# A change to a kernel

A Trainium2 kernel in Tile. Each change is traced through the code before it is run; then its result is given, and at the end why.

## The inputs

From the reference program:

~~~python
D_MODEL = 1024
BATCH = 1
SEQ = 256
DEPTH = 2
GRID_W = 64
CTX_LEN = 256
N_MIXERS = 2
N_LRU_LAYERS = (DEPTH + N_MIXERS - 1) // N_MIXERS
N_ATTN_LAYERS = DEPTH // N_MIXERS
D_RNN = D_MODEL
N_LRU_BLOCKS = 8
LRU_BLOCK = D_RNN // N_LRU_BLOCKS
CONV_W = 4
LRU_C = 8.0
HEAD_DIM = 64
N_HEADS = D_MODEL // HEAD_DIM
N_KV_HEADS = 4
KV_GROUP = N_HEADS // N_KV_HEADS
ROPE_THETA = 10000.0
Q_BLOCK = 128
N_EXPERTS = 16
N_EXPERT_GROUPS = 4
EXPERTS_PER_GROUP = N_EXPERTS // N_EXPERT_GROUPS
TOP_K = 2
EXPERT_FF = 512
N_MOD = 6
EPS = 1e-6
kernel_name = "hybrid_rglru_gqa_grouped_moe_dit"
~~~

The reference program's inputs, by name, type and shape:

~~~text
x: float32 [1, 256, 1024]
c: float32 [1, 1024]
ctx: float32 [1, 256, 1024]
c_ctx: float32 [1024]
ada_w: float32 [2, 1024, 6144]
ada_b: float32 [2, 6144]
norm_mix_w: float32 [2, 1024]
norm_ffn_w: float32 [2, 1024]
lru_in_w: float32 [1, 1024, 2048]
lru_conv_w: float32 [1, 4, 1024]
lru_conv_b: float32 [1, 1024]
lru_gate_a_w: float32 [1, 2, 8, 128, 128]
lru_gate_a_b: float32 [1, 2, 1024]
lru_gate_x_w: float32 [1, 2, 8, 128, 128]
lru_gate_x_b: float32 [1, 2, 1024]
lru_lambda: float32 [1, 2, 1024]
lru_out_w: float32 [1, 1024, 1024]
attn_qkv_w: float32 [1, 1024, 1536]
attn_q_norm_w: float32 [1, 64]
attn_k_norm_w: float32 [1, 64]
attn_o_w: float32 [1, 1024, 1024]
router_w: float32 [1024, 16]
router_b: float32 [16]
moe_w1: float32 [2, 16, 1024, 512]
moe_w3: float32 [2, 16, 1024, 512]
moe_w2: float32 [2, 16, 512, 1024]
~~~

## The kernel

This version passes the check below. Parts that the changes do not touch are left out, as marked.

~~~python
from contextlib import ExitStack
import concourse.bass as bass
import concourse.tile as tile
from concourse import mybir
from concourse._compat import with_exitstack
F32 = mybir.dt.float32
BF16 = mybir.dt.bfloat16
I32 = mybir.dt.int32
AF = mybir.ActivationFunctionType
ALU = mybir.AluOpType
AX = mybir.AxisListType
ET = mybir.EngineType
D = 1024
NK = 8
E = 16
FF = 512
EPS = 1e-6
NW = 7
AHEAD = 4
FAR = 8192
EARLY = [[(0, 4), (0, 5)], [(0, 6), (0, 7)], [(0, 8), (0, 9)], [(1, 0), (1, 1)], [(1, 2), (1, 3)], [(1, 4), (1, 5)],
         [(1, 6), (1, 7)], [(1, 8)]]
LATE = [sum(EARLY[0:4], []), sum(EARLY[4:8], []) + [(0, 10), (0, 11)]]
FIRST = 3
ORDERS = [[0, 12, 1, 11, 2, 10, 3, 9, 4, 8, 5, 7, 6], [0, 6, 1, 7, 2, 8, 3, 9, 4, 10, 5, 11, 12]]
FILL0, FILL1, FILL2 = [9, 10, 11], [], []
C_ID, C_LT, C_IO, C_D2, C_D4 = 0, 128, 256, 512, 640
C_COS, C_SIN = 768, 896
C_LM = 1024
C_P = 1040
C_J = 1041
C_CG = 1044
C_E = 1108
C_KEY = 1124
C_RANK = 1140
C_N = 1172
@with_exitstack
def hybrid_kernel(ctx: ExitStack, tc: tile.TileContext, x, c, ctxt, c_ctx, ada_w, ada_b, norm_mix_w, norm_ffn_w,
# ... lines 39 to 42 left out
    PSUM = bass.MemoryType.PSUM
    cp = ctx.enter_context(tc.tile_pool(name="const", bufs=1))
    wp = ctx.enter_context(tc.tile_pool(name="weights", bufs=NW))
    banks = {}
    def open_banks(name):
        banks["ctx"] = ExitStack()
        banks["pool"] = banks["ctx"].enter_context(tc.tile_pool(name=name, bufs=8, space=PSUM))
    open_banks("psum0")
    dp = ctx.enter_context(tc.tile_pool(name="dram", bufs=1, space=bass.MemoryType.DRAM))
    def bank(name="bank"):
        return banks["pool"].tile([128, 512], F32, tag="bank", name=name)
    def show(name, ap):
        if dbg is not None and name in dbg:
            nc.gpsimd.dma_start(dbg[name], ap)
    jobs = []
    live = {}
    state = {"sent": 0}
    counts, wanted, issued = {}, {}, []
    def kview(w, n0, n1):
        return w[:, n0:n1].rearrange("(k p) f -> p k f", p=128)
    def add_job(key, parts):
        jobs.append((key, parts))
    def send():
        if state["sent"] >= len(jobs):
            return
        key, parts = jobs[state["sent"]]
        state["sent"] += 1
        t = wp.tile([128, 4096], F32, tag="w", name="w")
        kw = {}
        if key[0] in ("w1", "w2", "w3") and key[2] >= FIRST:
# ... lines 73 to 79 left out
        for lo, hi, src in parts:
# ... lines 81 to 87 left out
            for d1, s1 in pieces:
                ins = nc.sync.dma_start(d1, s1, **kw)
                if len(issued) >= AHEAD:
                    tc.add_manual_dep(ins.ins, issued[-AHEAD].ins.name, mybir.DependencyInfo(
                        mybir.DependencyClass.Sync, mybir.DependencyReason.DATA), reason="few loads in flight")
                issued.append(ins)
        live[key] = t
    def take(key):
        return live[key]
    def done(key):
        live.pop(key)
        send()
    def ada_job(i, n):
        add_job(("ada", i, n), [(0, 4096, kview(ada_w[i], n * 512, n * 512 + 512))])
# ... lines 102 to 116 left out
    def moe_jobs(i):
        for e in range(E):
            for name, w in (("w1", moe_w1), ("w3", moe_w3), ("w2", moe_w2)):
                if e < FIRST:
                    add_job((name, i, e), [(0, 4096, w[i, e].rearrange("(k p) f -> p k f", p=128))])
                else:
                    add_job((name, i, e), lambda r, w=w: w[i, bass.ds(r, 1)].rearrange("o (k p) f -> p (o k) f", p=128))
# ... lines 124 to 135 left out
    cst = cp.tile([128, C_N], F32, name="cst")
# ... lines 137 to 139 left out
    ip = init.enter_context(tc.tile_pool(name="init", bufs=1))
    crow = ip.tile([16, 128], F32, name="crow")
    nc.scalar.dma_start(crow[0:8, :], c_ctx.rearrange("(k p) -> k p", p=128))
    nc.scalar.dma_start(crow[8:16, :], c[0].rearrange("(k p) -> k p", p=128))
    xr = cp.tile([128, 4, D], F32, name="xr")
# ... lines 145 to 148 left out
    v1 = ip.tile([128, 128], F32, name="v1")
    v2 = ip.tile([128, 128], F32, name="v2")
    nc.gpsimd.memset(v2, 0.0)
    def rows(t, at, src):
        n = src.shape[0]
        nc.scalar.dma_start(t[at:at + n, :], src)
# ... lines 155 to 162 left out
    rw = cp.tile([128, NK, E], F32, name="rw")
    nc.scalar.dma_start(rw, router_w.rearrange("(k p) e -> p k e", p=128))
    rb = cp.tile([128, E], F32, name="rb")
    nc.scalar.dma_start(rb, router_b.unsqueeze(0).to_broadcast([128, E]))
    qkw = cp.tile([128, 2, 64], F32, name="qkw")
    nc.scalar.dma_start(qkw[:, 0, :], attn_q_norm_w.to_broadcast([128, 64]))
    nc.scalar.dma_start(qkw[:, 1, :], attn_k_norm_w.to_broadcast([128, 64]))
    eps = cp.tile([128, 1], F32, name="eps")
    nc.vector.memset(eps, EPS)
    pt = bank()
    nc.tensor.transpose(pt[:, 0:16], crow, ident[0:16, 0:16])
    st = cp.tile([128, NK, 32], F32, name="st")
# ... lines 175 to 177 left out
    pt = bank()
    nc.tensor.transpose(pt[:, 0:128], v1, ident)
    nc.tensor.transpose(pt[:, 128:256], v2, ident)
    vt = cp.tile([128, 256], F32, name="vt")
# ... lines 182 to 186 left out
    lt_b = cp.tile([128, 128], BF16, name="lt_b")
    nc.vector.tensor_copy(lt_b, cst[:, C_LT:C_LT + 128])
    io_b = cp.tile([128, 256], BF16, name="io_b")
    nc.vector.tensor_copy(io_b, cst[:, C_IO:C_IO + 256])
    dup_b = cp.tile([128, 256], BF16, name="dup_b")
    nc.vector.tensor_copy(dup_b, cst[:, C_D2:C_D2 + 256])
    ones_b = cp.tile([128, 128], BF16, name="ones_b")
    nc.vector.memset(ones_b, 1.0)
    adT = [cp.tile([128, 48, 2], F32, name=f"adT{i}") for i in range(2)]
    adx = ctx.enter_context(tc.tile_pool(name="adx", bufs=2))
    def ada(i, n):
        w = take(("ada", i, n)).rearrange("p (k f) -> p k f", k=NK)
        pa = bank()
# ... lines 200 to 204 left out
        ra = adx.tile([128, 512], F32, tag="ra", name="ra")
# ... lines 206 to 209 left out
        rs = adx.tile([128, 4, 2], F32, tag="rs", name="rs")
# ... lines 211 to 213 left out
    SH_M, SC_M, G_M, SH_F, SC_F, G_F = range(6)
    def vec(i, m):
        return adT[i][:, m * 8:m * 8 + 8, :]
    def scale_vec(i, m, gain0, name):
        t = cp.tile([128, NK, 2], F32, name=name)
        g = vt[:, gain0 + i * 8:gain0 + i * 8 + 8].unsqueeze(2).to_broadcast([128, NK, 2])
        nc.vector.scalar_tensor_tensor(t, vec(i, m), 1.0, g, ALU.add, ALU.mult)
        return t
    def spread(dst, v, j):
        for h in range(2):
            pb = bank()
            for k in range(4):
                nc.tensor.matmul(pb[:, k * 128:(k + 1) * 128], v[:, 4 * h + k, j:j + 1].to_broadcast([128, 128]),
                                 ident, start=True, stop=True)
            nc.scalar.activation(dst[:, h * 512:(h + 1) * 512], pb, AF.Copy)
    def rstds(pool, srcs, junk):
        n = len(srcs)
        ss = pool.tile([128, 4], F32, tag="ss", name="ss")
        for a, s in enumerate(srcs):
            nc.scalar.activation(junk, s, AF.Square, accum_out=ss[:, a:a + 1])
        nc.scalar.activation(ss[:, 0:n], ss[:, 0:n], AF.Sqrt, bias=eps, scale=1.0 / D)
        rr = pool.tile([128, 4], F32, tag="rr", name="rr")
        nc.vector.reciprocal(rr[:, 0:n], ss[:, 0:n])
        return rr
    def mixer_in(pool, i, hT):
        junk = pool.tile([128, D], F32, tag="junk", name="junk", bufs=1)
        rr = rstds(pool, [xr[:, a, :] for a in range(4)], junk)
        A = scale_vec(i, SC_M, 96, f"am{i}")
        B = vec(i, SH_M)
        for j in range(2):
            xn = pool.tile([128, 2, D], F32, tag="xn", name="xn")
# ... lines 245 to 255 left out
    class Router:
        def __init__(self, i, chunks, pool):
            self.i, self.chunks, self.pool = i, chunks, pool
            C = len(chunks)
            self.conds = sorted({a // 2 for a in chunks})
            self.hr = dp.tile([128 * C, D], F32, name=f"hr{i}")
            self.yr = dp.tile([256 * C, D], F32, name=f"yr{i}")
            self.lg = cp.tile([128, C, E], F32, name=f"lg{i}")
            self.gm, self.ab, self.bb = {}, {}, {}
            for j in self.conds:
                self.gm[j] = pool.tile([128, D], F32, name=f"gm{j}", bufs=1)
                self.ab[j] = pool.tile([128, D], F32, name=f"ab{j}", bufs=1)
                self.bb[j] = pool.tile([128, D], F32, name=f"bb{j}", bufs=1)
        def spreads(self):
            A = scale_vec(self.i, SC_F, 112, f"af{self.i}")
            for j in self.conds:
                spread(self.gm[j], vec(self.i, G_M), j)
                spread(self.ab[j], A, j)
                spread(self.bb[j], vec(self.i, SH_F), j)
        def residual(self, n, half, pb):
            a = self.chunks[n]
            sl = slice(half * 512, half * 512 + 512)
            t = self.pool.tile([128, 512], F32, tag="rt", name="rt")
            nc.vector.tensor_mul(t, pb, self.gm[a // 2][:, sl])
            nc.vector.tensor_add(xr[:, a, sl], xr[:, a, sl], t)
        def norm(self, n):
            q, a = self.pool, self.chunks[n]
            ss = q.tile([128, 1], F32, tag="ss", name="ss")
            junk = q.tile([128, D], BF16, tag="junk", name="junk", bufs=1)
# ... lines 285 to 287 left out
            h = q.tile([128, D], F32, tag="h", name="h")
# ... lines 289 to 294 left out
        def turn(self, n):
            h = self.h
            self.hT = hT = self.pool.tile([128, D], F32, tag="hT", name="hT", bufs=1)
            for s in range(2):
                pb = bank()
                for k in range(4):
                    kk = 4 * s + k
                    nc.tensor.transpose(pb[:, k * 128:(k + 1) * 128], h[:, kk * 128:(kk + 1) * 128], ident)
                if s == 0:
                    nc.scalar.activation(hT[:, 0:512], pb, AF.Copy)
                else:
                    nc.vector.tensor_copy(hT[:, 512:1024], pb)
        def logits(self, n):
            pl = bank()
            for k in range(NK):
                nc.tensor.matmul(pl[:, 0:E], self.hT[:, k * 128:(k + 1) * 128], rw[:, k, :], start=k == 0, stop=k == NK - 1)
            nc.vector.tensor_add(self.lg[:, n, :], pl[:, 0:E], rb)
    def project_out(R, src, key):
        w = [take((key, s)).rearrange("p (k f) -> p k f", k=4) for s in range(2)]
        C = len(R.chunks)
# ... lines 315 to 332 left out
    k8 = cp.tile([128, 16], F32, name="k8")
    k8n = cp.tile([128, 16], F32, name="k8n")
    k4 = cp.tile([128, 16], F32, name="k4")
    sw = cp.tile([128, 4, 16], F32, name="sw")
# ... lines 337 to 356 left out
    with tc.tile_pool(name="big0", bufs=1) as bp:
        hctx = ExitStack()
        hp = hctx.enter_context(tc.tile_pool(name="h0", bufs=1))
        hT = hp.tile([128, NK, 512], F32, name="hT")
        yT = bp.tile([128, NK, 512], F32, name="yT")
        with tc.tile_pool(name="n0", bufs=2) as n0:
            mixer_in(n0, 0, hT)
        show("hT0", hT)
        with tc.tile_pool(name="m0", bufs=1) as mp:
            upad = [mp.tile([128, 2, 260], F32, name=f"upad{a}") for a in range(2)]
            for a in range(2):
                nc.gpsimd.memset(upad[a], 0.0)
            def front(b):
# ... lines 370 to 378 left out
                uc = mp.tile([128, 512], F32, tag="uc", name="uc", bufs=2)
# ... lines 380 to 385 left out
            def gate_mm(b, uc):
                g = take("gates").rearrange("p (m d n e) -> p m d n e", m=2, d=2, n=8)
                r = {}
                for m in range(2):
                    for d in range(2):
                        pg = bank()
                        nc.tensor.matmul(pg, g[:, m, d, b, :], uc, start=True, stop=True)
                        t = mp.tile([128, 512], F32, tag=f"g{m}{d}", name=f"g{m}{d}")
# ... lines 394 to 399 left out
            def back(b, uc, r, pg):
                e = {}
                for d in range(2):
                    col = d * 8 + b
                    e[d] = mp.tile([128, 512], F32, tag=f"e{d}", name=f"e{d}")
                    nc.scalar.activation(e[d], r[0, d], AF.Exp, scale=k8n[:, col:col + 1])
                    nc.scalar.activation(r[0, d], r[0, d], AF.Tanh, scale=k4[:, col:col + 1])
                gl = mp.tile([128, 512], F32, tag="gl", name="gl")
# ... lines 408 to 411 left out
                for d in range(2):
# ... lines 413 to 415 left out
                    h = mp.tile([128, 512], F32, tag=f"h{d}", name=f"h{d}")
# ... lines 417 to 426 left out
            def gelu_mm(b):
                w = take(("ing", b // 4)).rearrange("p (k f) -> p k f", k=NK)
                cs = slice((b % 4) * 128, (b % 4) * 128 + 128)
                pg = bank()
                for k in range(NK):
                    nc.tensor.matmul(pg, w[:, k, cs], hT[:, k, :], start=k == 0, stop=k == NK - 1)
                if b % 4 == 3:
                    done(("ing", b // 4))
                return pg
# ... lines 436 to 448 left out
        with tc.tile_pool(name="o0", bufs=2) as op:
# ... lines 450 to 455 left out
    def moe(R, filler):
        with ExitStack() as ctx2:
            moe_(R, ctx2.enter_context(tc.tile_pool(name=f"route{R.i}", bufs=1)), filler)
    def moe_(R, rp, filler):
        i, chunks, conds, hr, yr, lg = R.i, R.chunks, R.conds, R.hr, R.yr, R.lg
        C = len(chunks)
        T = 128 * C
        gf = {j: rp.tile([128, D], F32, name=f"gf{j}") for j in conds}
        with tc.tile_pool(name=f"r{i}", bufs=1) as q:
# ... lines 465 to 467 left out
            def small(shape, name, dt=F32):
                return q.tile(shape, dt, name=name, bufs=1)
            G4 = C * 4
            mx = small([128, C], "mx")
            nc.vector.tensor_reduce(mx, lg, AX.X, ALU.max)
# ... lines 473 to 478 left out
            show(f"p{i}", p)
            ltm = cst[:, C_LM:C_LM + 16]
            def ranks(v, n, name):
                v3 = v.rearrange("p (n i) -> p n i", i=4)
                vj = v3.unsqueeze(2).to_broadcast([128, n, 4, 4])
                vi = v3.unsqueeze(3).to_broadcast([128, n, 4, 4])
                gt = small([128, n, 16], name + "g")
                eq = small([128, n, 16], name + "e")
                nc.vector.tensor_tensor(gt.rearrange("p n (i j) -> p n i j", i=4), vj, vi, ALU.is_gt)
                nc.vector.tensor_tensor(eq.rearrange("p n (i j) -> p n i j", i=4), vj, vi, ALU.is_equal)
                nc.vector.tensor_mul(eq, eq, ltm.unsqueeze(1).to_broadcast([128, n, 16]))
                nc.vector.tensor_add(gt, gt, eq)
                rk = small([128, n * 4], name + "r")
                nc.vector.tensor_reduce(rk, gt.rearrange("p n (i j) -> p (n i) j", i=4), AX.X, ALU.add)
                return rk
            pf = p.rearrange("p c e -> p (c e)")
            rk = ranks(pf, G4, "k1")
            m = small([128, C * E], "m")
            nc.vector.tensor_scalar(m, rk, 1.5, None, ALU.is_lt)
            pm = small([128, C * E], "pm")
            nc.vector.tensor_mul(pm, pf, m)
# ... lines 500 to 516 left out
            cn = rp.tile([128, E], I32, name="cn")
            nc.vector.tensor_copy(cn, pcn[:, 0:E])
            show(f"cn{i}", cn)
            ps1 = rp.tile([128, C * E], F32, name="ps1")
            nc.vector.scalar_tensor_tensor(ps1, pp[:, 0:C * E], 1.0, m, ALU.add, ALU.mult)
            nc.vector.tensor_mul(pm, pf, m)
            nc.vector.tensor_reduce(mx, pm.rearrange("p (c e) -> p c e", c=C), AX.X, ALU.add)
            nc.vector.reciprocal(mx, mx)
            gate = small([128, C, E], "gate")
            nc.vector.tensor_mul(gate, pm.rearrange("p (c e) -> p c e", c=C), mx.unsqueeze(2).to_broadcast([128, C, E]))
            V = rp.tile([128, C, E, 6], BF16, name="V")
            cg = cst[:, C_CG:C_CG + C * E].rearrange("p (c e) -> p c e", c=C)
            nc.vector.tensor_copy(V[:, :, :, 0], cst[:, C_P:C_P + 1].unsqueeze(2).to_broadcast([128, C, E]))
            nc.vector.tensor_copy(V[:, :, :, 1], cg)
            def values(lo, hi, rkv, gv):
                nc.vector.scalar_tensor_tensor(V[:, :, lo:hi, 2], rkv[:, :, lo:hi], float(C), cg[:, :, lo:hi],
                                               ALU.mult, ALU.add)
                for s in range(3):
                    nc.vector.tensor_copy(V[:, :, lo:hi, 3 + s], gv[:, :, lo:hi])
                    if s < 2:
                        nc.vector.tensor_sub(gv[:, :, lo:hi], gv[:, :, lo:hi], V[:, :, lo:hi, 3 + s])
            cnf = small([128, E], "cnf")
            nc.vector.tensor_copy(cnf, pcn[:, 0:E])
            key = small([128, E], "key")
            nc.vector.scalar_tensor_tensor(key, cnf, 16.0, cst[:, C_KEY:C_KEY + E], ALU.mult, ALU.add)
            pk = small([128, E, E], "pk")
            nc.vector.tensor_tensor(pk, key.unsqueeze(1).to_broadcast([128, E, E]),
                                    key.unsqueeze(2).to_broadcast([128, E, E]), ALU.is_gt)
            nc.vector.tensor_reduce(key, pk, AX.X, ALU.add)
            nc.vector.tensor_tensor(pk, key.unsqueeze(1).to_broadcast([128, E, E]),
                                    cst[:, C_RANK + 16 * i:C_RANK + 16 * i + 16].unsqueeze(2).to_broadcast([128, E, E]),
                                    ALU.is_equal)
            def placed(dst, src):
                nn = src.shape[1]
                t = small([128, C, E, E], "placed")
                nc.vector.tensor_mul(t[:, 0:nn], pk.unsqueeze(1).to_broadcast([128, nn, E, E]),
                                     src.unsqueeze(2).to_broadcast([128, nn, E, E]))
                nc.vector.tensor_reduce(dst, t[:, 0:nn], AX.X, ALU.add)
            cnk = rp.tile([128, E], I32, name="cnk")
            eok = rp.tile([128, E], I32, name="eok")
            ck = small([128, 1, E], "ck")
            for d, src in ((cnk, cnf), (eok, cst[:, C_E:C_E + E])):
                placed(ck, src.unsqueeze(1))
                nc.vector.tensor_copy(d, ck[:, 0])
            counts[i] = (cnk, eok)
            rkp = small([128, C, E], "rkp")
            gp = small([128, C, E], "gp")
            psp = rp.tile([128, C, E], F32, name="psp")
            ps1v = ps1.rearrange("p (c e) -> p c e", c=C)
            placed(psp, ps1v)
            placed(rkp, rk.rearrange("p (c e) -> p c e", c=C))
            placed(gp, gate)
            values(0, FIRST, rk.rearrange("p (c e) -> p c e", c=C), gate)
            values(FIRST, E, rkp, gp)
        work = ExitStack()
        wk = work.enter_context(tc.tile_pool(name=f"moe{i}", bufs=2))
        banks["ctx"].close()
        mp = work.enter_context(tc.tile_pool(name=f"psm{i}", bufs=2, space=PSUM))
        def mbank(tag, bufs):
            return mp.tile([128, 512], F32, tag=tag, name=tag, bufs=bufs)
        class Lists:
            def __init__(self, e, b0, nb, pool, tag):
                self.e, self.b0, self.nb, self.pool, self.tag = e, b0, nb, pool, tag
            def match(self):
                self.ohs = []
                w = 128 * self.nb
                for n in range(C):
                    oh = wk.tile([128, w], BF16, tag=f"oh{self.tag}", name="oh", bufs=C)
                    at = (ps1v if self.e < FIRST else psp)[:, n, self.e:self.e + 1]
                    if self.b0 == 0:
                        nc.vector.tensor_scalar(oh[:, 0:w], io_b[:, 0:w], at, None, ALU.is_equal)
                    else:
                        nc.vector.tensor_scalar(oh[:, 0:w], io_b[:, 0:w], 128.0 * self.b0, at, ALU.add, ALU.is_equal)
                    self.ohs.append(oh)
            def collect(self):
                self.pr = mbank("ls", 1)
                w = self.nb * 6
                for b in range(self.nb):
                    for n in range(C):
                        nc.tensor.matmul(self.pr[:, b * 6:b * 6 + 6], self.ohs[n][:, b * 128:(b + 1) * 128],
                                         V[:, n, self.e, :], start=n == 0, stop=n == C - 1)
                self.r1 = wk.tile([128, w], BF16, tag=f"r1{self.tag}", name="r1", bufs=2)
                nc.vector.tensor_copy(self.r1, self.pr[:, 0:w])
            def index(self):
                m, w, tag = self.nb, self.nb * 6, self.tag
                for v in range(2):
                    nc.tensor.matmul(self.pr[:, 64 + v * w:64 + (v + 1) * w], dup_b[:, v * 128:(v + 1) * 128], self.r1,
                                     start=True, stop=True)
                r = wk.tile([128, 3, m, 6], F32, tag=f"r{tag}", name="r", bufs=1)
                nc.vector.tensor_copy(r[:, 0].rearrange("p e c -> p (e c)"), self.r1)
                bufs = 1 if tag == "x" else E
                gi = self.pool.tile([128, m], I32, tag=f"gi{tag}", name="gi", bufs=bufs)
                f = wk.tile([128, 3, m], F32, tag=f"f{tag}", name="f", bufs=1)
                nc.vector.scalar_tensor_tensor(f[:, 0], r[:, 0, :, 1], 128.0, r[:, 0, :, 0], ALU.mult, ALU.add)
                nc.vector.tensor_scalar(gi, f[:, 0], float(FAR), None, ALU.add)
                nc.vector.tensor_copy(r[:, 1:3].rearrange("p v e c -> p (v e c)"), self.pr[:, 64:64 + 2 * w])
                yi = self.pool.tile([128, 3, m], I32, tag=f"yi{tag}", name="yi", bufs=bufs)
                nc.vector.scalar_tensor_tensor(f, r[:, :, :, 2], 128.0, r[:, :, :, 0], ALU.mult, ALU.add)
                for v in range(3):
                    nc.vector.tensor_scalar(yi[:, v], f[:, v], float(1 << v), cst[:, C_J + v:C_J + v + 1], ALU.mult, ALU.add)
                gt = self.pool.tile([128, 3, m], F32, tag=f"gt{tag}", name="gt", bufs=bufs)
                nc.vector.tensor_add(gt, r[:, :, :, 5], r[:, :, :, 4])
                nc.vector.tensor_add(gt, gt, r[:, :, :, 3])
                self.gi, self.yi, self.gt = gi, yi, gt
        NX = 3
        xg = [wk.tile([128, D], F32, name=f"xg{a}", bufs=1) for a in range(NX)]
        xh = wk.tile([128, D], F32, name="xh", bufs=1)
        for t in xg + [xh]:
            nc.gpsimd.memset(t, 0.0)
        def gather(dst, idx, rows=128):
            nc.gpsimd.indirect_dma_start(out=dst[0:rows, :], out_offset=None, in_=hr[:, :],
                                         in_offset=bass.IndirectOffsetOnAxis(ap=idx[0:rows, :], axis=0),
                                         bounds_check=T - 1, oob_is_err=False)
        def turn(src, hT, act=True):
            for s in range(2):
                pb = mbank("tp", 2)
                for k in range(4):
                    kk = 4 * s + k
                    nc.tensor.transpose(pb[:, k * 128:(k + 1) * 128], src[:, kk * 128:(kk + 1) * 128], ident)
                dst = hT[:, 4 * s:4 * s + 4, :].rearrange("p k t -> p (k t)")
                if act:
                    nc.scalar.activation(dst, pb, AF.Copy)
                else:
                    nc.vector.tensor_copy(dst, pb)
        def up(v, hT, W1, W3, s):
            G = 1 << v
            Tn = 128 // G
            fg = FF // G
            p1, p3 = mbank("up", 2), mbank("up", 2)
            for pw, W in ((p1, W1), (p3, W3)):
                for k in range(NK):
                    for g in range(G):
                        nc.tensor.matmul(pw[g * Tn:(g + 1) * Tn, 0:fg], hT[:, k, 0:Tn], W[:, k, g * fg:(g + 1) * fg],
                                         start=k == 0, stop=k == NK - 1, skip_group_check=True)
            nc.scalar.activation(s[:, 0:fg], p1[:, 0:fg], AF.Silu)
            nc.vector.tensor_mul(s[:, 0:fg], s[:, 0:fg], p3[:, 0:fg])
        def flip(v, s, aT):
            fg = FF >> v
            pa = mbank("pa", 1)
            for q in range(fg // 128):
                nc.tensor.transpose(pa[:, q * 128:(q + 1) * 128], s[:, q * 128:(q + 1) * 128], ident)
            nc.vector.tensor_copy(aT[:, 0:fg], pa[:, 0:fg])
        def down(v, aT, W2, ls, b):
            G = 1 << v
            Tn = 128 // G
            nq = 4 // G
            y = wk.tile([128, D], F32, tag="y", name="y", bufs=2)
            dg = D // G
            order = sorted(range(4), key=lambda f: (f % nq, f))
            for h in range(2 if G == 1 else 1):
                py = mbank("py", 2)
                wd = min(dg, 512)
                for z, f in enumerate(order):
                    g, q = divmod(f, nq)
                    for j in range(G):
                        nc.tensor.matmul(py[j * Tn:(j + 1) * Tn, 0:wd], aT[:, q * 128 + g * Tn:q * 128 + (g + 1) * Tn],
                                         W2[:, f, j * dg + h * 512:j * dg + h * 512 + wd],
                                         start=z == 0, stop=z == 3, skip_group_check=True)
                nc.vector.tensor_scalar(y[:, h * 512:h * 512 + wd], py[:, 0:wd], ls.gt[:, v, b:b + 1], None, ALU.mult)
            nc.gpsimd.indirect_dma_start(out=yr[:, :].rearrange("r (g f) -> (r g) f", g=G),
                                         out_offset=bass.IndirectOffsetOnAxis(ap=ls.yi[:, v, b:b + 1], axis=0),
                                         in_=y[:, 0:dg], in_offset=None, bounds_check=2 * T * G - 1, oob_is_err=False)
        def pick(n, base, fn, none=None):
            with tc.If(n > base + 64) as c0:
                fn(0)
            with c0.Else():
                with tc.If(n > base + 32) as c1:
                    fn(1)
                with c1.Else():
                    with tc.If(n > base) as c2:
                        fn(2)
                    if none is not None:
                        with c2.Else():
                            none()
        main = [ET.PE, ET.Activation, ET.DVE, ET.Pool]
        info, npool = {}, {}
        def fetch(e):
            npool[e] = nc.values_load((cn if e < FIRST else cnk)[0:1, e:e + 1], engines=[ET.Pool], min_val=0, max_val=T)
            pick(npool[e], 0, lambda v: gather(xg[e % NX], info[e].gi[:, 0:1], 128 >> v))
        def fetch_next(e):
            with tc.If(npool[e] > 128):
                gather(xh, info[e].gi[:, 1:2])
        def new_hT():
            return wk.tile([128, NK, 128], F32, tag="hTe", name="hTe")
        for e in range(4):
            info[e] = Lists(e, 0, 2, rp, "m")
            info[e].match()
            info[e].collect()
            info[e].index()
            if e < 3:
                fetch(e)
            if e == 0:
                fetch_next(0)
        hT = new_hT()
        turn(xg[0], hT)
        info[4] = Lists(4, 0, 2, rp, "m")
        info[4].match()
        info[4].collect()
        for e in range(E):
            W1, W3, W2 = [take((w, i, e)).rearrange("p (k f) -> p k f", k=n) for w, n in (("w1", 8), ("w3", 8), ("w2", 4))]
            n = nc.values_load((cn if e < FIRST else cnk)[0:1, e:e + 1], engines=main, min_val=0, max_val=T)
            nxt = new_hT() if e + 1 < E else None
            aT = wk.tile([128, 512], F32, tag="aT", name="aT", bufs=1)
            aT1 = wk.tile([128, 512], F32, tag="aT1", name="aT1", bufs=1)
            if e + 3 < E:
                fetch(e + 3)
            if e + 5 < E:
                info[e + 5] = Lists(e + 5, 0, 2, rp, "m")
                info[e + 5].match()
            def rest(b):
                with tc.If(n > 128 * b):
                    one = Lists(e, b, 1, wk, "x")
                    one.match()
                    one.collect()
                    one.index()
                    gather(xh, one.gi)
                    hT2 = wk.tile([128, NK, 128], F32, tag="hTx", name="hTx", bufs=1)
                    turn(xh, hT2)
                    s2 = wk.tile([128, FF], F32, tag="s", name="s2")
                    up(0, hT2, W1, W3, s2)
                    aT2 = wk.tile([128, FF], F32, tag="aT2", name="aT2", bufs=1)
                    flip(0, s2, aT2)
                    down(0, aT2, W2, one, 0)
                    if b + 1 < C:
                        rest(b + 1)
            def ahead(act=False):
                if e + 1 < E:
                    turn(xg[(e + 1) % NX], nxt, act)
            def first(v):
                s = wk.tile([128, FF], F32, tag="s", name="s")
# ... lines 747 to 749 left out
                if v == 0:
                    with tc.If(n > 128):
                        hT1 = wk.tile([128, NK, 128], F32, tag="hTx", name="hTx", bufs=1)
                        turn(xh, hT1)
                        def again(v1):
                            s1 = wk.tile([128, FF], F32, tag="s", name="s1")
                            up(v1, hT1, W1, W3, s1)
                            flip(v1, s1, aT1)
# ... lines 758 to 760 left out
            def second(v):
                down(v, aT, W2, info[e], 0)
                if v == 0:
                    with tc.If(n > 128):
                        pick(n, 128, lambda v1: down(v1, aT1, W2, info[e], 1))
            pick(n, 0, first, ahead)
            if e + 1 < E:
                fetch_next(e + 1)
            if e + 4 < E:
                info[e + 4].index()
            if e + 5 < E:
                info[e + 5].collect()
            done(("w1", i, e))
            done(("w3", i, e))
            pick(n, 0, second)
            if e + 1 < E:
                done(("w2", i, e))
            hT = nxt
        work.close()
        open_banks(f"psum{i + 1}")
        with tc.tile_pool(name=f"fin{i}", bufs=2) as q:
            for n, a in enumerate(chunks):
                yy = q.tile([128, 2, D], F32, tag="yy", name="yy")
# ... lines 784 to 795 left out
    with ExitStack() as hctx:
        hp = hctx.enter_context(tc.tile_pool(name="h1", bufs=1))
        hT = hp.tile([128, NK, 512], F32, name="hT1")
        bctx = ExitStack()
        bp = bctx.enter_context(tc.tile_pool(name="big1", bufs=1))
        kT = bp.tile([128, 4, 512], F32, name="kT")
        vv = bp.tile([128, 4, 256], F32, name="vv")
        qT = bp.tile([128, 8, 256], F32, name="qT")
        with tc.tile_pool(name="n1", bufs=2) as n1:
            mixer_in(n1, 1, hT)
        with ExitStack() as actx:
            ap = actx.enter_context(tc.tile_pool(name="a1", bufs=2))
            rope = ap.tile([128, 2, 2, 2, 64], F32, name="rope", bufs=1)
            for m in range(2):
                for n in range(2):
# ... lines 811 to 815 left out
                    for t in range(2):
                        nc.vector.tensor_mul(sv[:, :, t, :], sin[:, :, t, :], wv[:, :, 1 - t, :])
            def project(key, chunk_list):
                w = take(key).rearrange("p (k f) -> p k f", k=NK)
                res = []
                for a in chunk_list:
                    pb = bank()
                    for k in range(NK):
                        nc.tensor.matmul(pb, hT[:, k, a * 128:(a + 1) * 128], w[:, k, :], start=k == 0, stop=k == NK - 1)
                    res.append(pb)
                done(key)
                return res
            def head_rstd(pbs, nh):
                n = len(pbs)
                ss = ap.tile([128, n, nh], F32, tag=f"hs{nh}", name="hss", bufs=1)
                for a, pb in enumerate(pbs):
                    sq = ap.tile([128, 512], F32, tag="sq", name="sq")
                    nc.scalar.activation(sq[:, 0:nh * 64], pb[:, 0:nh * 64], AF.Square)
                    nc.vector.tensor_reduce(ss[:, a, :], sq[:, 0:nh * 64].rearrange("p (h f) -> p h f", f=64), AX.X, ALU.add)
                nc.scalar.activation(ss, ss, AF.Sqrt, bias=eps, scale=1.0 / 64)
                nc.vector.reciprocal(ss, ss)
                return ss
            def rotate(dst, qn, m, n, nh):
                co = rope[:, m, n, 0, :].unsqueeze(1).to_broadcast([128, nh, 64])
                nc.vector.tensor_mul(dst, qn, co)
                dv = qn.rearrange("p h (a t f) -> p h a t f", a=2, t=2)
                sv = rope[:, m, n, 1, :].rearrange("p (a t f) -> p a t f", a=2, t=2)
                tmp = ap.tile([128, 512], F32, tag="rtmp", name="rtmp")
                tv = tmp[:, 0:nh * 64].rearrange("p (h a t f) -> p h a t f", a=2, t=2, f=16)
                for t in range(2):
                    for a2 in range(2):
                        nc.vector.tensor_mul(tv[:, :, a2, t, :], dv[:, :, a2, 1 - t, :],
                                             sv[:, a2, t, :].unsqueeze(1).to_broadcast([128, nh, 16]))
                nc.vector.tensor_add(dst, dst, tmp[:, 0:nh * 64].rearrange("p (h f) -> p h f", f=64))
            def keys(kvs):
                rs = head_rstd(kvs, 4)
                for a in range(4):
                    nc.scalar.activation(vv[:, a, :], kvs[a][:, 256:512], AF.Copy)
                    kn = ap.tile([128, 4, 64], F32, tag="kn", name="kn")
                    nc.vector.tensor_mul(kn, kvs[a][:, 0:256].rearrange("p (h f) -> p h f", f=64),
                                         rs[:, a, :].unsqueeze(2).to_broadcast([128, 4, 64]))
                    kd = ap.tile([128, 4, 2, 64], F32, tag="kd", name="kd")
# ... lines 858 to 866 left out
            def queries(half, qs):
                rs = head_rstd(qs, 8)
                for n in range(2):
                    qn = ap.tile([128, 8, 64], F32, tag="qn", name="qn")
                    nc.vector.tensor_mul(qn, qs[n].rearrange("p (h f) -> p h f", f=64),
                                         rs[:, n, :].unsqueeze(2).to_broadcast([128, 8, 64]))
                    qq = ap.tile([128, 8, 64], F32, tag="qq", name="qq")
# ... lines 874 to 888 left out
        with tc.tile_pool(name="a2", bufs=2) as ap:
            oT = hT[:, :, 0:256]
            pT, pes = {}, {}
            def score(pr, u, n):
# ... lines 893 to 896 left out
                mx = ap.tile([128, 2], F32, tag="mx", name="mx", bufs=4)
                nc.vector.tensor_reduce(mx[:, 0:1], sb, AX.X, ALU.max)
                nc.vector.tensor_scalar(mx[:, 0:1], mx[:, 0:1], -0.125, None, ALU.mult)
                pe = ap.tile([128, 512], F32, tag="pe", name="pe", bufs=4)
# ... lines 901 to 904 left out
            def flip(pr, u, n):
                if n == 0:
                    pT[pr, u] = ap.tile([128, 4, 256], F32, tag=f"pT{u}", name="pT")
                pe = pes.pop((pr, u, n))
                tb = bank()
                for s in range(4):
                    nc.tensor.transpose(tb[:, s * 128:(s + 1) * 128], pe[:, s * 128:(s + 1) * 128], ident)
                dst = pT[pr, u][:, :, n * 128:(n + 1) * 128]
                if n == 0:
                    nc.vector.tensor_copy(dst, tb.rearrange("p (s t) -> p s t", s=4))
                else:
                    nc.scalar.activation(dst, tb.rearrange("p (s t) -> p s t", s=4), AF.Copy)
            def weigh(pr):
                kv = pr // 2
                ob = bank()
                for s in range(4):
                    for u in range(2):
                        nc.tensor.matmul(ob[64 * u:64 * u + 64, 0:256], vv[:, s, kv * 64:kv * 64 + 64], pT[pr, u][:, s, :],
                                         start=s == 0, stop=s == 3, skip_group_check=True)
                nc.scalar.activation(oT[:, pr, :], ob[:, 0:256], AF.Copy)
# ... lines 925 to 934 left out
        with tc.tile_pool(name="o1", bufs=2) as op:
# ... lines 936 to 975 left out
_INS = ['x', 'c', 'ctx', 'c_ctx', 'ada_w', 'ada_b', 'norm_mix_w', 'norm_ffn_w', 'lru_in_w', 'lru_conv_w', 'lru_conv_b',
        'lru_gate_a_w', 'lru_gate_a_b', 'lru_gate_x_w', 'lru_gate_x_b', 'lru_lambda', 'lru_out_w', 'attn_qkv_w',
        'attn_q_norm_w', 'attn_k_norm_w', 'attn_o_w', 'router_w', 'router_b', 'moe_w1', 'moe_w3', 'moe_w2']
_OUTS = [((1, 256, 1024), 'float32')]
def kernel(**inputs):
# ... lines 981 to 987 left out
    for name in _INS + ['consts']:
        a = _constants() if name == 'consts' else _np.ascontiguousarray(inputs[name])
        arrays[f"in_{name}_dram"] = a
        args.append(nc.dram_tensor(f"in_{name}_dram", a.shape, _mybir.dt.from_np(a.dtype), kind="ExternalInput").ap())
    for i, (shape, dtype) in enumerate(_OUTS):
        dt = _mybir.dt.from_np(_np.dtype(dtype))
        args.append(nc.dram_tensor(f"out_{i}_dram", shape, dt, kind="ExternalOutput").ap())
# ... lines 995 to 1000 left out
~~~

## The check

Each version is built for the chip and then run in the instruction-level simulator with its race detector on. The run must end, and the outputs must be finite and agree with the reference within bounds. A version can fail by a data race, a semaphore race, a deadlock, NaN or inf, wrong values, a read of memory that it has not written, or a refusal by the build. The simulator fills memory that was never written with NaN and refuses most reads of bytes that still belong to an earlier tile. Tile gives a tile its slot at its first write; tiles of one tag take their slots in the order in which the code first writes them, while other ready work may be reordered; a deadlock over slots is found when the kernel is built.

## Change 1, to the kernel above

~~~diff
--- before.py
+++ after.py
@@ -465,6 +465,10 @@
             filler()
             for j in conds:
                 spread(gf[j], vec(i, G_F), j)
+            V = rp.tile([128, C, E, 6], BF16, name="V")
+            cg = cst[:, C_CG:C_CG + C * E].rearrange("p (c e) -> p c e", c=C)
+            nc.vector.tensor_copy(V[:, :, :, 0], cst[:, C_P:C_P + 1].unsqueeze(2).to_broadcast([128, C, E]))
+            nc.vector.tensor_copy(V[:, :, :, 1], cg)
             def small(shape, name, dt=F32):
                 return q.tile(shape, dt, name=name, bufs=1)
             G4 = C * 4
@@ -478,7 +482,7 @@
             nc.vector.tensor_mul(p, p, mx.unsqueeze(2).to_broadcast([128, C, E]))
             show(f"p{i}", p)
             ltm = cst[:, C_LM:C_LM + 16]
-            def ranks(v, n, name):
+            def ranks(v, n, name, pool=q):
                 v3 = v.rearrange("p (n i) -> p n i", i=4)
                 vj = v3.unsqueeze(2).to_broadcast([128, n, 4, 4])
                 vi = v3.unsqueeze(3).to_broadcast([128, n, 4, 4])
@@ -488,11 +492,11 @@
                 nc.vector.tensor_tensor(eq.rearrange("p n (i j) -> p n i j", i=4), vj, vi, ALU.is_equal)
                 nc.vector.tensor_mul(eq, eq, ltm.unsqueeze(1).to_broadcast([128, n, 16]))
                 nc.vector.tensor_add(gt, gt, eq)
-                rk = small([128, n * 4], name + "r")
+                rk = pool.tile([128, n * 4], F32, name=name + "r", bufs=1)
                 nc.vector.tensor_reduce(rk, gt.rearrange("p n (i j) -> p (n i) j", i=4), AX.X, ALU.add)
                 return rk
             pf = p.rearrange("p c e -> p (c e)")
-            rk = ranks(pf, G4, "k1")
+            rk = ranks(pf, G4, "k1", rp)
             m = small([128, C * E], "m")
             nc.vector.tensor_scalar(m, rk, 1.5, None, ALU.is_lt)
             pm = small([128, C * E], "pm")
@@ -516,18 +520,17 @@
                 nc.tensor.matmul(pcn[:, 0:E], ones_b, mb[:, n * E:(n + 1) * E], start=n == 0, stop=n == C - 1)
             cn = rp.tile([128, E], I32, name="cn")
             nc.vector.tensor_copy(cn, pcn[:, 0:E])
+            cnf = rp.tile([128, E], F32, name="cnf")
+            nc.vector.tensor_copy(cnf, pcn[:, 0:E])
             show(f"cn{i}", cn)
             ps1 = rp.tile([128, C * E], F32, name="ps1")
             nc.vector.scalar_tensor_tensor(ps1, pp[:, 0:C * E], 1.0, m, ALU.add, ALU.mult)
             nc.vector.tensor_mul(pm, pf, m)
             nc.vector.tensor_reduce(mx, pm.rearrange("p (c e) -> p c e", c=C), AX.X, ALU.add)
             nc.vector.reciprocal(mx, mx)
-            gate = small([128, C, E], "gate")
+            gate = rp.tile([128, C, E], F32, name="gate")
+            rk = rk.rearrange("p (c e) -> p c e", c=C)
             nc.vector.tensor_mul(gate, pm.rearrange("p (c e) -> p c e", c=C), mx.unsqueeze(2).to_broadcast([128, C, E]))
-            V = rp.tile([128, C, E, 6], BF16, name="V")
-            cg = cst[:, C_CG:C_CG + C * E].rearrange("p (c e) -> p c e", c=C)
-            nc.vector.tensor_copy(V[:, :, :, 0], cst[:, C_P:C_P + 1].unsqueeze(2).to_broadcast([128, C, E]))
-            nc.vector.tensor_copy(V[:, :, :, 1], cg)
             def values(lo, hi, rkv, gv):
                 nc.vector.scalar_tensor_tensor(V[:, :, lo:hi, 2], rkv[:, :, lo:hi], float(C), cg[:, :, lo:hi],
                                                ALU.mult, ALU.add)
@@ -535,39 +538,8 @@
                     nc.vector.tensor_copy(V[:, :, lo:hi, 3 + s], gv[:, :, lo:hi])
                     if s < 2:
                         nc.vector.tensor_sub(gv[:, :, lo:hi], gv[:, :, lo:hi], V[:, :, lo:hi, 3 + s])
-            cnf = small([128, E], "cnf")
-            nc.vector.tensor_copy(cnf, pcn[:, 0:E])
-            key = small([128, E], "key")
-            nc.vector.scalar_tensor_tensor(key, cnf, 16.0, cst[:, C_KEY:C_KEY + E], ALU.mult, ALU.add)
-            pk = small([128, E, E], "pk")
-            nc.vector.tensor_tensor(pk, key.unsqueeze(1).to_broadcast([128, E, E]),
-                                    key.unsqueeze(2).to_broadcast([128, E, E]), ALU.is_gt)
-            nc.vector.tensor_reduce(key, pk, AX.X, ALU.add)
-            nc.vector.tensor_tensor(pk, key.unsqueeze(1).to_broadcast([128, E, E]),
-                                    cst[:, C_RANK + 16 * i:C_RANK + 16 * i + 16].unsqueeze(2).to_broadcast([128, E, E]),
-                                    ALU.is_equal)
-            def placed(dst, src):
-                nn = src.shape[1]
-                t = small([128, C, E, E], "placed")
-                nc.vector.tensor_mul(t[:, 0:nn], pk.unsqueeze(1).to_broadcast([128, nn, E, E]),
-                                     src.unsqueeze(2).to_broadcast([128, nn, E, E]))
-                nc.vector.tensor_reduce(dst, t[:, 0:nn], AX.X, ALU.add)
-            cnk = rp.tile([128, E], I32, name="cnk")
-            eok = rp.tile([128, E], I32, name="eok")
-            ck = small([128, 1, E], "ck")
-            for d, src in ((cnk, cnf), (eok, cst[:, C_E:C_E + E])):
-                placed(ck, src.unsqueeze(1))
-                nc.vector.tensor_copy(d, ck[:, 0])
-            counts[i] = (cnk, eok)
-            rkp = small([128, C, E], "rkp")
-            gp = small([128, C, E], "gp")
-            psp = rp.tile([128, C, E], F32, name="psp")
-            ps1v = ps1.rearrange("p (c e) -> p c e", c=C)
-            placed(psp, ps1v)
-            placed(rkp, rk.rearrange("p (c e) -> p c e", c=C))
-            placed(gp, gate)
-            values(0, FIRST, rk.rearrange("p (c e) -> p c e", c=C), gate)
-            values(FIRST, E, rkp, gp)
+            values(0, FIRST, rk, gate)
+        ps1v = ps1.rearrange("p (c e) -> p c e", c=C)
         work = ExitStack()
         wk = work.enter_context(tc.tile_pool(name=f"moe{i}", bufs=2))
         banks["ctx"].close()
@@ -581,7 +553,7 @@
                 self.ohs = []
                 w = 128 * self.nb
                 for n in range(C):
-                    oh = wk.tile([128, w], BF16, tag=f"oh{self.tag}", name="oh", bufs=C)
+                    oh = wk.tile([128, w], BF16, tag=f"oh{self.tag}", name="oh", bufs=2 * C if self.tag == "m" else C)
                     at = (ps1v if self.e < FIRST else psp)[:, n, self.e:self.e + 1]
                     if self.b0 == 0:
                         nc.vector.tensor_scalar(oh[:, 0:w], io_b[:, 0:w], at, None, ALU.is_equal)
@@ -589,7 +561,7 @@
                         nc.vector.tensor_scalar(oh[:, 0:w], io_b[:, 0:w], 128.0 * self.b0, at, ALU.add, ALU.is_equal)
                     self.ohs.append(oh)
             def collect(self):
-                self.pr = mbank("ls", 1)
+                self.pr = mbank("ls", 1) if self.tag == "m" else mbank("py", 2)
                 w = self.nb * 6
                 for b in range(self.nb):
                     for n in range(C):
@@ -655,7 +627,8 @@
             pa = mbank("pa", 1)
             for q in range(fg // 128):
                 nc.tensor.transpose(pa[:, q * 128:(q + 1) * 128], s[:, q * 128:(q + 1) * 128], ident)
-            nc.vector.tensor_copy(aT[:, 0:fg], pa[:, 0:fg])
+            for lo in range(0, fg, 256):
+                nc.vector.tensor_copy(aT[:, lo:min(fg, lo + 256)], pa[:, lo:min(fg, lo + 256)])
         def down(v, aT, W2, ls, b):
             G = 1 << v
             Tn = 128 // G
@@ -672,7 +645,11 @@
                         nc.tensor.matmul(py[j * Tn:(j + 1) * Tn, 0:wd], aT[:, q * 128 + g * Tn:q * 128 + (g + 1) * Tn],
                                          W2[:, f, j * dg + h * 512:j * dg + h * 512 + wd],
                                          start=z == 0, stop=z == 3, skip_group_check=True)
-                nc.vector.tensor_scalar(y[:, h * 512:h * 512 + wd], py[:, 0:wd], ls.gt[:, v, b:b + 1], None, ALU.mult)
+                dst = y[:, h * 512:h * 512 + wd]
+                if h == 0:
+                    nc.vector.tensor_scalar(dst, py[:, 0:wd], ls.gt[:, v, b:b + 1], None, ALU.mult)
+                else:
+                    nc.scalar.activation(dst, py[:, 0:wd], AF.Copy, scale=ls.gt[:, v, b:b + 1])
             nc.gpsimd.indirect_dma_start(out=yr[:, :].rearrange("r (g f) -> (r g) f", g=G),
                                          out_offset=bass.IndirectOffsetOnAxis(ap=ls.yi[:, v, b:b + 1], axis=0),
                                          in_=y[:, 0:dg], in_offset=None, bounds_check=2 * T * G - 1, oob_is_err=False)
@@ -690,6 +667,7 @@
                             none()
         main = [ET.PE, ET.Activation, ET.DVE, ET.Pool]
         info, npool = {}, {}
+        psp = rp.tile([128, C, E], F32, name="psp")
         def fetch(e):
             npool[e] = nc.values_load((cn if e < FIRST else cnk)[0:1, e:e + 1], engines=[ET.Pool], min_val=0, max_val=T)
             pick(npool[e], 0, lambda v: gather(xg[e % NX], info[e].gi[:, 0:1], 128 >> v))
@@ -698,31 +676,57 @@
                 gather(xh, info[e].gi[:, 1:2])
         def new_hT():
             return wk.tile([128, NK, 128], F32, tag="hTe", name="hTe")
-        for e in range(4):
+        def order():
+            key = rp.tile([128, E], F32, name="key")
+            nc.vector.scalar_tensor_tensor(key, cnf, 16.0, cst[:, C_KEY:C_KEY + E], ALU.mult, ALU.add)
+            pk = wk.tile([128, D], F32, tag="y", name="pk")[:, 0:E * E].rearrange("p (k e) -> p k e", k=E)
+            nc.vector.tensor_tensor(pk, key.unsqueeze(1).to_broadcast([128, E, E]),
+                                    key.unsqueeze(2).to_broadcast([128, E, E]), ALU.is_gt)
+            nc.vector.tensor_reduce(key, pk, AX.X, ALU.add)
+            nc.vector.tensor_tensor(pk, key.unsqueeze(1).to_broadcast([128, E, E]),
+                                    cst[:, C_RANK + 16 * i:C_RANK + 16 * i + 16].unsqueeze(2).to_broadcast([128, E, E]),
+                                    ALU.is_equal)
+            t = wk.tile([128, D], F32, tag="y", name="pt")[:, 0:C * E * E].rearrange("p (c k e) -> p c k e", c=C, k=E)
+            def placed(dst, src):
+                nn = src.shape[1]
+                nc.vector.tensor_mul(t[:, 0:nn], pk.unsqueeze(1).to_broadcast([128, nn, E, E]),
+                                     src.unsqueeze(2).to_broadcast([128, nn, E, E]))
+                nc.vector.tensor_reduce(dst, t[:, 0:nn], AX.X, ALU.add)
+            cnk = rp.tile([128, E], I32, name="cnk")
+            eok = rp.tile([128, E], I32, name="eok")
+            ck = rp.tile([128, 1, E], F32, name="ck")
+            for d, src in ((cnk, cnf), (eok, cst[:, C_E:C_E + E])):
+                placed(ck, src.unsqueeze(1))
+                nc.vector.tensor_copy(d, ck[:, 0])
+            rkp = rp.tile([128, C, E], F32, name="rkp")
+            gp = rp.tile([128, C, E], F32, name="gp")
+            placed(psp, ps1v)
+            placed(rkp, rk)
+            placed(gp, gate)
+            values(FIRST, E, rkp, gp)
+            return cnk, eok
+        def lists(e):
             info[e] = Lists(e, 0, 2, rp, "m")
             info[e].match()
+        hT = new_hT()
+        for e in range(FIRST):
+            lists(e)
             info[e].collect()
             info[e].index()
-            if e < 3:
-                fetch(e)
+            fetch(e)
             if e == 0:
                 fetch_next(0)
-        hT = new_hT()
         turn(xg[0], hT)
-        info[4] = Lists(4, 0, 2, rp, "m")
-        info[4].match()
-        info[4].collect()
+        cnk, eok = counts[i] = order()
+        lists(3)
+        pinned = tc.manual_schedule(engines={ET.PE, ET.Activation, ET.DVE, ET.Pool})
+        work.enter_context(pinned)
+        n = nc.values_load(cn[0:1, 0:1], engines=main, min_val=0, max_val=T)
         for e in range(E):
-            W1, W3, W2 = [take((w, i, e)).rearrange("p (k f) -> p k f", k=n) for w, n in (("w1", 8), ("w3", 8), ("w2", 4))]
-            n = nc.values_load((cn if e < FIRST else cnk)[0:1, e:e + 1], engines=main, min_val=0, max_val=T)
+            W1, W3, W2 = [take((w, i, e)).rearrange("p (k f) -> p k f", k=n_) for w, n_ in (("w1", 8), ("w3", 8), ("w2", 4))]
             nxt = new_hT() if e + 1 < E else None
             aT = wk.tile([128, 512], F32, tag="aT", name="aT", bufs=1)
             aT1 = wk.tile([128, 512], F32, tag="aT1", name="aT1", bufs=1)
-            if e + 3 < E:
-                fetch(e + 3)
-            if e + 5 < E:
-                info[e + 5] = Lists(e + 5, 0, 2, rp, "m")
-                info[e + 5].match()
             def rest(b):
                 with tc.If(n > 128 * b):
                     one = Lists(e, b, 1, wk, "x")
@@ -764,18 +768,24 @@
                     with tc.If(n > 128):
                         pick(n, 128, lambda v1: down(v1, aT1, W2, info[e], 1))
             pick(n, 0, first, ahead)
+            if e == 0:
+                info[3].collect()
+            if e + 3 < E:
+                info[e + 3].index()
+            if e + 4 < E:
+                lists(e + 4)
+                info[e + 4].collect()
             if e + 1 < E:
+                n1 = nc.values_load((cn if e + 1 < FIRST else cnk)[0:1, e + 1:e + 2], engines=main, min_val=0, max_val=T)
                 fetch_next(e + 1)
-            if e + 4 < E:
-                info[e + 4].index()
-            if e + 5 < E:
-                info[e + 5].collect()
+            if e + 3 < E:
+                fetch(e + 3)
             done(("w1", i, e))
             done(("w3", i, e))
             pick(n, 0, second)
             if e + 1 < E:
                 done(("w2", i, e))
-            hT = nxt
+            hT, n = nxt, n1
         work.close()
         open_banks(f"psum{i + 1}")
         with tc.tile_pool(name=f"fin{i}", bufs=2) as q:
~~~

### Trace

1. Hunks in order.
- `V`, `cg` and V's two constant columns move to the head of routing.
- `ranks` gains `pool=q`; the first `rk` goes to `rp`.
- `cnf` and `gate` go to `rp`; `rk` becomes a [128, C, E] view.
- The ordering block (`key`, `pk`, `placed`, `cnk`, `eok`, `psp`, `rkp`, `gp`) leaves; only `values(0, FIRST, rk, gate)` stays.
- `oh` for tag "m" gets 2*C slots.
- `collect` for tag "x" takes its bank from "py".
- `flip` copies 256 columns at a time.
- `down` sends h == 1 through ScalarE.
- `psp` is created early; `order()` and `lists(e)` appear; three experts are prepared, then `order()`, then `lists(3)`.
- A `manual_schedule` context covers the loop; index, match, collect, fetch and the count load are resequenced, with `n1` carried to the next trip.

2. V and the first columns. V is in `rp`, and both early copies read only `cst`. Columns 2 to 5 for experts 0..2 are written by `values(0, FIRST, rk, gate)` before any `collect`; those for 3..15 by `values(FIRST, E, rkp, gp)` inside `order()`, which precedes `info[3].collect()`. All six columns have a writer.

3. Lifetimes past `q`. `order()` runs after pool `q` has closed. It reads `cnf`, `ps1v`, `rk`, `gate`, `cst` and `cg`. `cnf` is written by `nc.vector.tensor_copy(cnf, pcn[:, 0:E])` in `rp`; `ps1`, `rk` and `gate` are also `rp` tiles. No read reaches a tile of `q`; `m`, `pm`, `mx` and `pf` stop at routing. `pcn` is read before `banks["ctx"].close()`.

4. Is `gate` still intact when `placed(gp, gate)` runs? It is not: `values(0, FIRST, rk, gate)` subtracts in place from `gv[:, :, lo:hi]`, so experts 0..2 now hold residuals, whereas before `placed(gp, gate)` came first. What matters is positions 3..15 of `gp`. The loop runs position e < FIRST with expert e's weights and `cn`, the others by `eok`, so the passing version needs experts 0..2 outside positions 3..15, or they would be run twice; `ORDERS` holds 13 entries, which is 16 - 3. `C_KEY`'s values are in `_constants`, left out. `pk` is zero for the wrong experts, and zero times a finite residual is zero. Only `gp[:, :, 0:3]` is altered, and `values(FIRST, E, rkp, gp)` never reads it.

5. `order()` shapes. `pk` is 256 of 1024 columns of a "y" tile; `t` is C*E*E columns: 4*256 = 1024 for C = 4, 512 for C = 2. Both fit, and they are different tiles of a two-slot tag. `key` is read by `is_gt` before the reduction overwrites it, and `is_equal` rewrites `pk` after that reduction. `ck` is copied to `cnk` before the second `placed` rewrites it. The first `y` of `down` reuses pk's slot only after all accesses to `pk`, all of which precede it.

6. Python names. `fetch(0..2)` evaluates `cn`, so the unbound `cnk` is not touched before `cnk, eok = counts[i] = order()`. Inside `down`, `order = sorted(...)` is local. The weight comprehension uses `n_`. At e = 15 `n1` keeps its value from e = 14; it is bound and afterwards unused as a count.

7. Is `counts[i]` needed before `order()`? `send` is partly left out. `done` in the loop calls it, and with 7 slots the loads ahead of the loop reach moe jobs 0..6, while expert 3 begins at job 9. No `done` lies between the old and the new position.

8. The "ls" bank, one slot. Before the loop, experts 0, 1, 2 each collect then index. At e = 0: collect(3), index(3), lists(4), collect(4). At e = 1: index(4), lists(5), collect(5). At e = 11: index(14), collect(15); at e = 12: index(15). Each new `pr` follows the previous one's last read, so a fixed program order cannot wait on itself here. `oh` has 8 slots for C = 4, and lists(3) and lists(4) hold four each.

9. "py" for "x". In `rest`, `collect` and `index` finish with `pr` before `down` takes two py tiles. `second` comes later in code. The bank total stays ls 1, tp 2, up 2, pa 1, py 2 = 8. Where `rest` is called is left out; inside `rest` the order is sound.

10. Gather buffers. `fetch(3)` at e = 0 overwrites `xg[0]`, read by the opening `turn(xg[0], hT)`. At e = 7 `fetch(10)` overwrites `xg[1]`, last read by `ahead` at e = 6. At e = 12 `fetch(15)` writes `xg[0]`; `ahead` at e = 14 reads it. Each `fetch` follows its `index`, so `gi` is written. `fetch_next(e + 1)` uses `npool[e + 1]`, loaded at e - 2 or in the prologue, and comes after `first` has read `xh`.

11. `flip` halves. For fg = 512 the ranges are 0:256 and 256:512; for 256 and 128 one range each. Could the first copy overlap transposes 2 and 3 in one bank? All four transposes precede the copies in code, and same-bank accesses of two engines in one tile are serialised. That closes the bank question.

12. ScalarE in `down`. The Trainium skill's ScalarE page lets scale be a `[128,1]` per-partition pointer, and ScalarE reads fp32 PSUM. `ls.gt` is F32 and one column. The two halves of `y` are disjoint, and the scatter depends on both writers. The builder's operand handling for Copy with such a scale is not printed.

13. Pinned order. The program text is itself a valid order: each instruction's inputs and slots come from earlier text, by steps 8 to 10. The weight slots: done(w1), done(w3) follow `first`, and done(w2) follows `second`; SP is not pinned. No cycle appears.

14. Space in the expert phase, bytes per partition. `cst` 4688, `xr` 16384, weights 114688: 135760. Other printed constants and `adx`: about 10.7 K, giving 146.5 K. `rp`: old 10560, plus 256 + 64 + 256 + 64 + 64 + 256 + 256 = 1216. `wk`: old about 50528, plus 2048 for `oh`. The sum is about 210.8 K against about 212,800. About 2 KiB remains before small-tile padding, which costs under 1 KiB at 32 bytes per tile. Left-out constant tiles could use the rest, but no printed line exceeds the limit.

15. Forecast. No fault followed. The riskiest new access is `placed(gp, gate)` after the in-place subtraction, closed by `values(FIRST, E, rkp, gp)` reading only positions 3 and up. Remaining doubt lies in space and the pinned schedule. A pass is expected.

Verdict before the run: it passes the check (chance of passing: 77 in 100).

### Result

The version passed the check.

## Why change 1 passed

A near version deadlocked:

~~~text
DeadlockException: Deadlock detected!
Tile ls_2577 (needed by I-2578, InstMatmult from kernel.py::568) is waiting for a slot of tag 'ls' (without tag= or offset=, a tile's tag is its name) of pool 'psm0' (bufs=1); all of that tag's slots are held by ls_2558.
Tile w_2761 (needed by I-2782, InstDMACopy from kernel.py::89) is waiting for a slot of tag 'w' (without tag= or offset=, a tile's tag is its name) of pool 'weights' (bufs=7); all of that tag's slots are held by w_1557, w_1560, w_1605, w_1627, w_1649, w_2644, w_2647.
If the tiles on a line above must be live at the same time, raise bufs= for their tag or give some of them another tag.
[cut]
~~~

From that version to this one:

~~~diff
--- before.py
+++ after.py
@@ -562,5 +562,5 @@
                     self.ohs.append(oh)
             def collect(self):
-                self.pr = mbank("ls", 1)
+                self.pr = mbank("ls", 1) if self.tag == "m" else mbank("py", 2)
                 w = self.nb * 6
                 for b in range(self.nb):
@@ -771,9 +771,9 @@
             if e == 0:
                 info[3].collect()
+            if e + 3 < E:
+                info[e + 3].index()
             if e + 4 < E:
                 lists(e + 4)
                 info[e + 4].collect()
-            if e + 3 < E:
-                info[e + 3].index()
             if e + 1 < E:
                 n1 = nc.values_load((cn if e + 1 < FIRST else cnk)[0:1, e + 1:e + 2], engines=main, min_val=0, max_val=T)
~~~

The easiest break is the single "ls" bank under a pinned order. `collect` fills `self.pr` and the later `index` still reads it, so a second list may collect only after the first has indexed. Tile refuses a slot while the older tile has reads to come; the message shows such a wait, with the slot still held by the older tile, and the code adds `manual_schedule` on PE, Activation, DVE and Pool.

In this version, trip 0 runs `info[3].collect()`, `info[e + 3].index()`, then `info[e + 4].collect()`. In the near version, `index` came after that second `collect`, so the new bank waited on a read placed behind it. The ids fit likely experts 3 and 4: if tiles and instructions share one counter, 2558 plus 8 matmuls, `r1`, its copy and four `oh` tiles with their compares ends just before 2577. The "w" line is likely fallout, since `second`, which holds the last reads of expert 0's `w2`, stands later.

The same pending `pr` spans `second(e)` and `first(e + 1)`. `second`, as printed, calls no `rest`; one in `first` would ask for "ls" too, so `mbank("py", 2)` for tag "x" keeps it off the held bank. Where `rest` is called is left out, and no run shown has that hunk alone.

The kernel before the change had `index(e + 4)` before `collect(e + 5)`, and with no pinned order `index` was free to move ahead of the If.

The trace in hindsight. The forecast was right. Step 8 decided it: collect(3), index(3), collect(4) at trip 0, then index(4), collect(5), so each "ls" tile is read out before the next is written. Step 9 checked the "py" bank of `rest` but did not set down that "ls" stays held across `first(e + 1)`, which is why the move matters if `rest` is called there. Step 14 recounts to 210804 of about 212,800 bytes, leaving about 2,000. Step 4 leaned on the left-out `C_KEY` values and step 7 on `send`; step 9 left the call of `rest` open. The pass settles the space and pinned-order doubts for the build, and says nothing about the chip.

To carry over. When a loop is placed under a fixed schedule, list for each one-slot tag the last read of every tile against the next tile's first write in program order, including tiles held across a conditional that asks for the same tag.
